# A change to a kernel

A Trainium2 kernel in Tile. Each change is traced through the code before it is run; then its result is given, and at the end why.

## The inputs

From the reference program:

~~~python
D_MODEL = 1024
BATCH = 1
SEQ = 256
DEPTH = 2
N_MIXERS = 4
N_PER_MIXER = tuple((DEPTH - m + N_MIXERS - 1) // N_MIXERS for m in range(N_MIXERS))
PLE_DIM = 256
ROPE_THETA = 10000.0
EPS = 1e-6
Q_BLOCK = 128
D_FF = (-((-8 * D_MODEL) // 3) + 255) // 256 * 256
GLA_HEADS = 4
GLA_DK = D_MODEL // 2
GLA_DV = D_MODEL
GLA_HK = GLA_DK // GLA_HEADS
GLA_HV = GLA_DV // GLA_HEADS
GLA_RANK = 16
GLA_TAU = 16.0
GLA_CHUNK = 64
GLA_IN = 2 * GLA_DK + 2 * GLA_DV + 2 * GLA_RANK
DIFF_HEAD_DIM = 64
DIFF_HEADS = D_MODEL // (2 * DIFF_HEAD_DIM)
DIFF_IN = 3 * D_MODEL
SSD_D_INNER = 2 * D_MODEL
SSD_HEAD_DIM = 64
SSD_HEADS = SSD_D_INNER // SSD_HEAD_DIM
SSD_GROUPS = 8
SSD_STATE = 128
SSD_CONV = 5
SSD_CHUNK = 128
SSD_CONV_DIM = SSD_D_INNER + 2 * SSD_GROUPS * SSD_STATE
SSD_IN = SSD_D_INNER + SSD_CONV_DIM + 2 * SSD_HEADS
DIL_PAIRS = ((128, 1), (512, 4), (2048, 16))
DIL_GROUPS = len(DIL_PAIRS)
DIL_HEADS = 16
DIL_HEAD_DIM = 64
DIL_WIDTH = DIL_HEADS * DIL_HEAD_DIM
def setup_inputs(seed=0):
    out = dict(first_inputs(seed))
    for name, value in second_inputs(seed + 1).items():
        if name != "x":
            out[name + "_2"] = value
    return out
def setup_inputs(seed=0):
    import zlib
    import numpy as np
    out = dict(_drawn_inputs(seed))
    spreads = {}
    factors = {'ple_norm': 4.369,
     'gla_b_gate_f': 8.0,
     'gla_b_gate_b': 8.0,
     'diff_lam_q1': 4.683,
     'diff_lam_k1': 6.922,
     'diff_lam_q2': 3.745,
     'diff_lam_k2': 6.36,
     'norm_g_2': 4.069,
     'q_norm_g_2': 8.0,
     'k_norm_g_2': 8.0}
    for name, (base, spread) in spreads.items():
        noise = np.random.default_rng([zlib.crc32(name.encode()), seed]).standard_normal(out[name].shape)
        drawn = base * np.exp(spread * noise) if base else spread * noise
        out[name] = jnp.asarray(drawn.astype(out[name].dtype))
    for name, factor in factors.items():
        out[name] = (out[name] * factor).astype(out[name].dtype)
    return out
~~~

## The kernel

This version passes the check below. Parts that the changes do not touch are left out, as marked.

~~~python
# ... lines 1 to 5 stand in the diff
import concourse.tile as tile
from concourse import mybir
from concourse._compat import with_exitstack
F32 = mybir.dt.float32
F32R = mybir.dt.float32r
I32 = mybir.dt.int32
AF = mybir.ActivationFunctionType
ALU = mybir.AluOpType
AX = mybir.AxisListType
P = 128
D = 1024
KT = D // P
T = 256
FF = 2816
# ... lines 20 to 26 stand in the diff
SMALL = {}
_off = 0
for _name, _n in (
# ... lines 30 to 36 left out
for _name, _n in (("gq", 128), ("gqs", 128), ("gk", 128), ("gks", 128), ("lam", 256)):
# ... lines 38 to 47 left out
def body(ctx: ExitStack, tc: tile.TileContext, a, out: bass.AP):
# ... lines 49 to 51 left out
    wraw = ctx.enter_context(tc.tile_pool(name="wraw", bufs=RAWS))
    whip = ctx.enter_context(tc.tile_pool(name="whip", bufs=AHEAD + 3))
    wlop = ctx.enter_context(tc.tile_pool(name="wlop", bufs=AHEAD + 2))
    hp = ctx.enter_context(tc.tile_pool(name="hp", bufs=8))
    xp = ctx.enter_context(tc.tile_pool(name="xp", bufs=8))
    sp = ctx.enter_context(tc.tile_pool(name="sp", bufs=2))
# ... lines 58 to 60 left out
    def t2(dt=F32):
        return sp.tile([P, 2, T], dt, tag="t2", name="t2", bufs=5)
    def t1(dt=F32):
        return sp.tile([P, T], dt, tag="t1", name="t1", bufs=5)
    def new_h():
        return hp.tile([P, 2, T], F32, tag="h", name="h")
    def new_x():
        return [xp.tile([P, 2, T], F32R, tag=n, name=n) for n in ("xh", "xl")]
    def bank():
        return psg.tile([P, 2, T], F32, tag="g", name="g")
    def pm():
        return psm.tile([P, 2, T], F32, tag="m", name="m")
    def bc2(t):
        return t[:, None, :].to_broadcast([P, 2, T])
# ... lines 75 to 82 stand in the diff
            raws[state["load"]] = raw
            state["load"] += 1
    def ahead():
        while True:
            load()
            u = state["hi"]
            if u < min(len(seq), now[0] + AHEAD + 2):
                key, j, k0, kn, c = seq[u]
                hi = whip.tile([P, CW // 2], F32R, tag="whi", name="whi")
                nc.scalar.copy(hi[:, :kn * c], raws[u][:, :kn * c])
                his[u] = hi
                state["hi"] += 1
            u = state["lo"]
            if u >= min(len(seq), now[0] + AHEAD + 1):
                break
            key, j, k0, kn, c = seq[u]
            hi = his.pop(u)
            lo = wlop.tile([P, CW // 2], F32R, tag="wlo", name="wlo")
            nc.vector.tensor_sub(lo[:, :kn * c], raws.pop(u)[:, :kn * c], hi[:, :kn * c].bitcast(F32))
            ready[u] = [(hi[:, k * c:(k + 1) * c], lo[:, k * c:(k + 1) * c]) for k in range(kn)]
            state["lo"] += 1
        load()
    def at(d, fn):
        side.setdefault(now[0] + d, []).append(fn)
    def turn(fn):
        ahead()
        for f in side.pop(now[0], []):
            f()
        fn(ready.pop(now[0]))
        now[0] += 1
    def mm3(ps, lh, ll, rh, rl, first, last, **kw):
        nc.tensor.matmul(ps, lh, rh, start=first, stop=False, **kw)
# ... lines 115 to 125 stand in the diff
                    ps = box["ps"]
                    for k, (wh, wl) in enumerate(ks):
                        xh, xl = xs[kk + k]
                        for s in range(2):
                            c = slice(s * P, (s + 1) * P)
                            ops = (xh[:, c], xl[:, c], wh, wl) if natural else (wh[:, c], wl[:, c], xh, xl)
                            mm3(ps[:, s], *ops, s + kk + k == 0, kk + k == total - 1, skip_group_check=True)
# ... lines 133 to 144 stand in the diff
        o, w = SMALL[name]
        return small[:, o + i:o + i + (n or w)]
    def cn(name):
# ... lines 148 to 153 left out
    def rsq(o, i, scale, bias, shape, nm):
        t = t1() if nm == "b" else sp.tile(shape, F32, tag="ln" + nm, name="ln")
        nc.scalar.activation(t, i, AF.Ln, bias=bias, scale=scale)
        nc.scalar.activation(o, t, AF.Exp, scale=-0.5)
    def split_into(hi, lo, src):
        nc.scalar.copy(hi, src)
        nc.vector.tensor_sub(lo, src, hi.bitcast(F32))
    class Norm:
        def __init__(self, gi, natural):
            self.gi, self.natural, self.xs, self.acc = gi, natural, [], None
        def part(self, i, h):
            xh, xl = new_x()
            for j in range(2):
                g = sm("gain", self.gi * 8 + 2 * i + j, 1)
                nc.scalar.activation(xh[:, j], h[:, j], AF.Copy, scale=g)
# ... lines 169 to 184 stand in the diff
            self.rb = sp.tile([P, T], F32, tag="rb", name="rb")
            if self.natural:
# ... lines 187 to 191 left out
            rsq(self.rb, ps[:, 0], 1.0 / D, eps_c, [P, T], "b")
            if self.natural:
                pv = psn[:, :8].rearrange("p (t c) -> p t c", c=4)[:, :, 0]
                self.rn = sp.tile([P, 2], F32, tag="rn", name="rn")
                rsq(self.rn, pv, 1.0 / D, eps_c, [P, 2], "n")
                self.ev = sp.tile([P, 2], F32, tag="ev", name="ev")
                nc.vector.tensor_scalar(self.ev, pv, EPS / D, EPS * EPS, op0=ALU.mult, op1=ALU.add)
    norms = [Norm(0, True), Norm(1, False), Norm(2, False), Norm(3, True), Norm(4, False), Norm(5, False),
             Norm(6, False), Norm(7, True)]
    hs = [[] for _ in range(9)]
    proj, hpj = {}, {}
    def give(p, h):
        i = len(hs[p])
        hs[p].append(h)
# ... lines 206 to 208 left out
        norms[p].part(i, h)
        if p in (2, 5):
            n = new_h()
# ... lines 212 to 229 stand in the diff
        def load():
            pT = t2()
            nc.sync.dma_start(pT, a["pT"][:, layer])
            xh, xl = [sp.tile([P, 2, T], F32R, tag="px", name="px") for _ in range(2)]
            split_into(xh, xl, pT)
            xs.extend((xh[:, k], xl[:, k]) for k in range(2))
        def evac(ps):
            t = hp.tile([P, 2, T], F32, tag="pj", name="pj", bufs=4)
            nc.scalar.activation(t, ps, AF.Copy, scale=0.5)
            proj[layer].append(t)
        def fn(ks):
            for i in range(2):
                ps = bank()
                for k in range(2):
                    wh, wl = ks[2 * i + k]
                    for s in range(2):
                        c = slice(s * P, (s + 1) * P)
                        mm3(ps[:, s], wh[:, c], wl[:, c], *xs[k], s + k == 0, k == 1, skip_group_check=True)
                at(1, lambda ps=ps: evac(ps))
        return load, [(("ple_p", layer, 4 * i, 4, 256), fn) for i in range(2)]
    def ple_plan(layer):
        p = 3 * layer + 2
# ... lines 252 to 267 stand in the diff
        S = SimpleNamespace(act=[])
        def done(ps, f):
            g = t1()
            nc.vector.tensor_mul(g, ps[:, 0], N.rb)
            sg = t1()
            nc.scalar.activation(sg, g, AF.Silu)
            def rest():
                t3 = t1()
                nc.vector.tensor_mul(t3, sg, ps[:, 1])
                if f < 8:
                    if f % 2 == 0:
                        S.spare = new_x()
                    ah, al = S.spare[0][:, f % 2], S.spare[1][:, f % 2]
                else:
                    ah, al = [S.fp.tile([P, T], F32R, tag=n, name=n, bufs=FT - 8) for n in ("ah", "al")]
# ... lines 283 to 290 stand in the diff
            with tc.tile_pool(name=f"ff{layer}", bufs=1) as S.fp:
                yield
        return woven(ins) + [u for c in outs for u in c], room
    def gla_plan():
        N = norms[0]
        xs = N.xs
        H, C = 4, 64
        S = SimpleNamespace(og=[], la={}, b={}, ab={}, q3={}, kk={}, kd={}, st={}, S={}, on={}, rr={}, o={})
        load, proj_u = proj_units(0)
        def z_fn(ks, half):
            if half == 0:
                S.psz = bank()
            for k, (wh, wl) in enumerate(ks):
# ... lines 304 to 310 stand in the diff
            Z = S.gp.tile([96, T], F32R, name="Z")
# ... lines 312 to 325 stand in the diff
            la = S.gp.tile([P, H, T], F32, tag="la", name="la", bufs=2)
            ab = S.gp.tile([P, H, T], F32, tag="gb", name="ab", bufs=1)
            for hh in range(2):
                ps = pm()
                for j in range(2):
                    h = 2 * hh + j
                    nc.tensor.matmul(ps[:, j], S.G[:, d * 512 + h * P:d * 512 + (h + 1) * P], S.Z,
                                     start=True, stop=True)
                for j in range(2):
                    h = 2 * hh + j
                    b = sm("bgate", d * 4 + h, 1)
                    nc.scalar.activation(ab[:, h], ps[:, j], AF.Abs, bias=b)
                    nc.vector.tensor_scalar(la[:, h], ps[:, j], b, 0.0, op0=ALU.add, op1=ALU.min)
            S.la[d], S.ab[d] = la, ab
        def soft(d):
            ab = S.ab[d]
            nc.scalar.activation(ab, ab, AF.Exp, scale=-1.0)
            nc.scalar.activation(ab, ab, AF.Ln, bias=one_c)
        def scan(d):
            la = S.la[d]
            nc.vector.tensor_sub(la, la, S.ab[d])
            b = S.gp.tile([P, 1024], F32, tag="b", name="b", bufs=2).rearrange("p (x c) -> p x c", c=C)
            for h in range(H):
                nc.vector.tensor_tensor_scan(b[:, 4 * h:4 * h + 4].rearrange("p x c -> p (x c)"),
                                             S.rmask.rearrange("p x c -> p (x c)"), la[:, h], 0.0,
                                             ALU.mult, ALU.add)
            S.b[d] = b
        def ends():
            b = S.b[1]
            e = S.la[1].rearrange("p h (n c) -> p (h n) c", c=C)
            nc.vector.tensor_sub(e, b, e)
            nc.vector.tensor_sub(e, b[:, :, C - 1:C].to_broadcast([P, 16, C]), e)
        def decay(d):
# ... lines 359 to 361 left out
            nc.scalar.activation(ep, e, AF.Exp, scale=1.0 / 16.0)
            dc = S.gp.tile([P, H, 4], F32, tag="dc", name="dc", bufs=2)
            nc.scalar.activation(dc.rearrange("p h n -> p (h n)"), b[:, :, C - 1], AF.Exp, scale=1.0 / 16.0)
            nc.scalar.activation(e, e, AF.Exp, scale=-1.0 / 16.0)
# ... lines 366 to 378 left out
        def keys(d):
            K = S.gp.tile([P, 16, C], F32, tag="kk", name="kk", bufs=2)
            nc.vector.tensor_mul(K, S.k.rearrange("p h (n c) -> p (h n) c", c=C), S.en)
            kdt = t2().rearrange("p a (b c) -> p (a b) c", c=P).rearrange("p h (n c) -> p h n c", c=C)
            nc.vector.tensor_mul(kdt, K.rearrange("p (h n) c -> p h n c", n=4)[:, :, 2 * d:2 * d + 2],
                                 S.dd[:, :, :, None].to_broadcast([P, H, 2, C]))
            S.kk[d] = K
            def trans():
                ps = pm().rearrange("p a (b c) -> p (a b) c", c=P)
                for h in range(H):
                    nc.tensor.transpose(ps[:, h], kdt[:, h].rearrange("p n c -> p (n c)"), ident)
# ... lines 390 to 396 stand in the diff
                if q:
                    S.q = t
                else:
                    S.k = t
            t = S.q if q else S.k
            nc.vector.scalar_tensor_tensor(t[:, 2 * i:2 * i + 2], ps, P ** -0.5 if q else 1.0, bc2(N.rb),
                                           op0=ALU.mult, op1=ALU.mult)
        def v_done(ps, i):
            if i == 0:
                S.v = [S.gp.tile([P, 1024], F32, tag="b", name="v", bufs=2) for _ in range(2)]
            for t in range(2):
                nc.scalar.activation(S.v[t][:, i * 256:(i + 1) * 256], ps[:, t], AF.Copy, scale=N.rn[:, t:t + 1])
        def scores(h):
            if h == 0:
                S.stt = S.gp.tile([P, 8, P], F32, tag="gb", name="st", bufs=1)
            for t in range(2):
                ps = pm()
                for d in range(2):
                    nc.tensor.matmul(
                        ps[:, d, :192],
                        S.kk[d].rearrange("p (m n) c -> p m (n c)", n=2)[:, 2 * h + t],
                        S.q3[d][:, 2 * h + t].rearrange("p n c -> p (n c)"), start=True, stop=True)
                s = S.stt[:, 2 * h + t]
                nc.scalar.copy(s[0:C], ps[0:C, 0, 0:2 * C])
                nc.scalar.copy(s[C:P], ps[C:P, 1, C:3 * C])
                nc.vector.copy_predicated(s[0:C, 0:C], cn("dmask")[0:C].bitcast(I32), ps[0:C, 1, 0:C])
                nc.vector.copy_predicated(s[C:P, C:P], cn("dmask")[C:P].bitcast(I32), ps[C:P, 0, 2 * C:3 * C])
                S.st[h, t] = s
        def states(h):
            ps = pm()
            for d in range(2):
                nc.tensor.matmul(ps[:, d], S.kd[d][:, h], S.v[d][:, h * 256:(h + 1) * 256], start=True, stop=True)
            if h % 2 == 0:
                S.s2 = S.gp.tile([P, 2, 2, T], F32, tag="la", name="S", bufs=2)
            S.S[h] = S.s2[:, h % 2]
            nc.scalar.copy(S.S[h], ps)
        def outs(h):
# ... lines 434 to 443 left out
            sq = t2()
            nc.scalar.activation(sq, ps, AF.Square)
            s2 = t1()
            nc.vector.tensor_add(s2, sq[:, 0], sq[:, 1])
            def norm():
# ... lines 449 to 451 left out
                rsq(rbo, pq, 1.0 / 256, eps_c, [P, T], "b")
                if h % 2 == 0:
                    S.o4 = S.gp.tile([P, 2, 2, T], F32, tag="kk", name="on", bufs=2)
                S.on[h] = S.o4[:, h % 2]
# ... lines 456 to 462 stand in the diff
            rr = S.r4[:, h % 2]
            nc.vector.tensor_mul(rr, ps, bc2(N.rb))
            def silu():
                nc.scalar.activation(rr, rr, AF.Silu)
            def rest():
                o2 = t2()
                nc.vector.tensor_mul(o2, S.on[h], rr)
# ... lines 470 to 482 stand in the diff
        for j in range(4):
# ... lines 484 to 490 stand in the diff
            with tc.tile_pool(name="gla", bufs=1) as S.gp:
                graw = S.gp.tile([96, 1024], F32, tag="ep", name="graw", bufs=1)
                nc.sync.dma_start(graw, a["gla_g"])
                nc.sync.dma_start(const, a["const"])
                def prepare():
# ... lines 496 to 498 left out
                    S.rmask = S.gp.tile([P, 4, C], F32, name="rmask")
                    nc.vector.memset(S.rmask, 1.0)
# ... lines 501 to 510 stand in the diff
        sq = t2()
        nc.scalar.activation(sq, ps, AF.Square)
        ss = sp.tile([P, 2, 4], F32, tag="ss8", name="ss8")
        nc.vector.tensor_reduce(ss, sq.rearrange("p t (u c) -> p t u c", c=64), axis=AX.X, op=ALU.add)
        ms = sp.tile([P, 2, 4], F32, tag="ms8", name="ms8")
        nc.vector.scalar_tensor_tensor(ms, ss, 1.0 / 64, N.ev[:, :, None].to_broadcast([P, 2, 4]),
                                       op0=ALU.mult, op1=ALU.add)
        rsq(r, ms, 1.0, 0.0, [P, 2, 4], "8")
    def trans_split(dst, src, scale=None):
        ps = pm()
        for c in range(2):
            for t in range(2):
                nc.tensor.transpose(ps[:, c, t * P:(t + 1) * P], src[:, t, c * P:(c + 1) * P], ident)
        if scale is None:
            split_into(dst[0], dst[1], ps)
        else:
            nc.scalar.activation(dst[0], ps, AF.Copy, scale=scale)
            nc.vector.scalar_tensor_tensor(dst[1], ps, scale, dst[0].bitcast(F32),
                                           op0=ALU.mult, op1=ALU.subtract)
# ... lines 530 to 533 left out
    def diff_plan():
        N = norms[3]
        S = SimpleNamespace(og=[], rq={}, qT={}, kT={}, aT={}, tabs={}, el={}, pr={}, sc={})
        load, proj_u = proj_units(1)
        def tmp(tag, bufs, dt=F32):
            return S.gp.tile([P, 2, T], dt, tag=tag, name=tag, bufs=bufs)
        def prepare():
# ... lines 541 to 544 left out
            rot = [tmp("e", 4).rearrange("p a b -> p (a b)") for _ in range(2)]
            for i in range(2):
                nc.sync.dma_start(rot[i], a["rot"][:, i])
            for nm in ("q", "k"):
                for ti, (tb, g) in enumerate((("cos", "g" + nm), ("sin", "g" + nm + "s"))):
                    t = S.gp.tile([P, 4, P], F32, name=nm + tb)
# ... lines 551 to 553 left out
                    S.tabs[nm, tb] = t
            S.v = S.gp.tile([P, 2, 1024], F32, name="v")
            def lam():
# ... lines 557 to 563 left out
                S.nlam = S.gp.tile([P, 1], F32, name="nlam")
                nc.vector.tensor_sub(S.nlam, le[:, 1:2], le[:, 0:1])
# ... lines 566 to 572 stand in the diff
            nc.vector.tensor_mul(m1, ps, S.tabs[nm, "cos"].rearrange("p (t h) c -> p t (h c)", t=2))
            m2v = m2.rearrange("p t (u s c) -> p (t u) s c", s=2, c=32)
            pw = ps.rearrange("p t (u s c) -> p (t u) s c", s=2, c=32)
            tv = S.tabs[nm, "sin"].rearrange("p x (u s c) -> p (x u) s c", s=2, c=32)
            for s in range(2):
                nc.vector.tensor_mul(m2v[:, :, s], pw[:, :, 1 - s], tv[:, :, s])
            ro = tmp("ro", 2)
            nc.gpsimd.tensor_add(ro, m1, m2)
            head_rms(ps, N, r)
            hi, lo = tmp(nm + "h", 2, F32R), tmp(nm + "l", 2, F32R)
            if nm == "k":
                nc.vector.tensor_mul(units64(ro), units64(ro), per64(r))
                S.kT[i] = (hi, lo)
            else:
                sc = S.gp.tile([P, 2, 2, 4], F32, tag="rqs", name="rqs", bufs=3)
                nc.vector.tensor_scalar(sc[:, 0], r, 0.125, None, op0=ALU.mult)
# ... lines 589 to 601 stand in the diff
        def scores(h):
            i, hl = divmod(h, 2)
            (qh, ql), (kh, kl) = S.qT[i], S.kT[i]
            l = S.gp.tile([P, 2, 2], F32, tag="l", name="l", bufs=3)
            pr = []
            for c in range(2):
                r0 = slice(64 * c, 64 * c + 64)
                ps = pm()
                for t in range(2):
                    mm3(ps[:, t], qh[r0, hl, t * P:(t + 1) * P], ql[r0, hl, t * P:(t + 1) * P],
                        kh[r0, hl], kl[r0, hl], True, True)
                mx = sp.tile([P, 2], F32, tag="mx", name="mx")
                nc.vector.tensor_reduce(mx, ps, axis=AX.X, op=ALU.max)
                nb = sp.tile([P, 2], F32, tag="nb", name="nb")
                nc.vector.tensor_mul(nb, mx, S.rq[i][:, 1, :, 2 * hl + c])
                e = tmp("e", 4)
                for t in range(2):
                    nc.scalar.activation(e[:, t], ps[:, t], AF.Exp, bias=nb[:, t:t + 1],
                                         scale=S.rq[i][:, 0, t, 2 * hl + c:2 * hl + c + 1],
                                         accum_out=l[:, c, t:t + 1])
                pr.append(e)
            S.pr[h] = pr, l
        def mix(h):
            pr, l = S.pr.pop(h)
            i, hl = divmod(h, 2)
            if hl == 0:
                S.el[i] = S.gp.tile([P, 2, 2], F32, tag="el", name="el", bufs=3)
            w = S.gp.tile([P, 2], F32, tag="w", name="w", bufs=2)
            nc.vector.reciprocal(w, l[:, 1])
            nc.vector.tensor_mul(w, w, l[:, 0])
            nc.vector.tensor_scalar(w, w, S.nlam, None, op0=ALU.mult)
            nc.vector.scalar_tensor_tensor(S.el[i][:, :, hl], l[:, 0], EPS, l[:, 0], op0=ALU.mult, op1=ALU.mult)
            for t in range(2):
                nc.vector.scalar_tensor_tensor(pr[0][:, t], pr[1][:, t], w[:, t:t + 1], pr[0][:, t],
                                               op0=ALU.mult, op1=ALU.add)
            S.sc[h] = pr[0]
        def turned(h):
            m = S.sc.pop(h)
            ps = pm()
            for t in range(2):
                for k in range(2):
                    nc.tensor.transpose(ps[:, k, t * P:(t + 1) * P], m[:, t, k * P:(k + 1) * P], ident)
            aT = tmp("aT", 4)
            nc.scalar.copy(aT, ps)
            S.aT[h] = aT
        def pv(i):
            ps = pm().rearrange("p t (j c) -> p t j c", c=P)
            for t in range(2):
                for j in range(2):
                    h = 2 * i + j
                    for k in range(2):
                        nc.tensor.matmul(ps[:, t, j], S.aT[h][:, k, t * P:(t + 1) * P],
                                         S.v[:, k, h * P:(h + 1) * P], start=k == 0, stop=k == 1)
            sq = t2()
            nc.scalar.activation(sq, ps.rearrange("p t j c -> p t (j c)"), AF.Square)
            ss = sp.tile([P, 2, 2], F32, tag="ss4", name="ss4")
            nc.vector.tensor_reduce(ss, sq.rearrange("p t (j c) -> p t j c", c=P), axis=AX.X, op=ALU.add)
            ms = sp.tile([P, 2, 2], F32, tag="ms4", name="ms4")
            nc.vector.scalar_tensor_tensor(ms, ss, 1.0 / P, S.el[i], op0=ALU.mult, op1=ALU.add)
            ro = sp.tile([P, 2, 2], F32, tag="ro4", name="ro4")
            rsq(ro, ms, 1.0, 0.0, [P, 2, 2], "4")
            on = t2()
            nc.vector.tensor_mul(on.rearrange("p t (j c) -> p (t j) c", c=P), ps.rearrange("p t j c -> p (t j) c"),
                                 ro.rearrange("p t j -> p (t j)")[:, :, None].to_broadcast([P, 4, P]))
            def last():
# ... lines 667 to 688 stand in the diff
        S = SimpleNamespace(ys=[], c2={})
        def cx(ps, i):
            if i == 0:
                S.rb2 = S.gp.tile([P, T], F32, name="rb2")
                nc.vector.tensor_mul(S.rb2, N.rb, N.rb)
            cs = t1()
            nc.vector.tensor_mul(cs, ps[:, 0], S.rb2)
            u = S.gp.tile([P, T + 2], F32, tag="u", name="u", bufs=2)
# ... lines 697 to 699 left out
            c0 = S.gp.tile([P, T], F32, tag="c0", name="c0", bufs=2)
            nc.scalar.activation(c0, u[:, 0:T], AF.Copy, scale=cw[:, 0:1])
            def rest():
                c1 = t1()
                nc.vector.scalar_tensor_tensor(c1, u[:, 1:T + 1], cw[:, 1:2], c0, op0=ALU.mult, op1=ALU.add)
                c2 = S.gp.tile([P, T], F32, tag="c2", name="c2", bufs=2)
                nc.vector.scalar_tensor_tensor(c2, u[:, 2:T + 2], cw[:, 2:3], c1, op0=ALU.mult, op1=ALU.add)
                S.c2[i] = c2
            at(1, rest)
        def bz(ps, i):
            zr = t1()
            nc.vector.tensor_mul(zr, ps[:, 1], N.rb)
            sz = t1()
            nc.scalar.activation(sz, zr, AF.Silu)
            def rest():
                y1 = t1()
                nc.vector.tensor_mul(y1, S.c2[i], ps[:, 0])
                y2 = t1()
                nc.vector.tensor_mul(y2, y1, sz)
                if i % 2 == 0:
                    S.y = new_x()
                yh, yl = S.y[0][:, i % 2], S.y[1][:, i % 2]
                split_into(yh, yl, y2)
                S.ys.append((yh, yl))
# ... lines 724 to 736 stand in the diff
        def tmp(tag, bufs, dt=F32):
            return S.gp.tile([P, 2, T], dt, tag=tag, name=tag, bufs=bufs)
        def prepare():
            S.alibi = S.gp.tile([P, 384], F32, name="alibi")
            nc.sync.dma_start(S.alibi, a["alibi"])
            S.gg = S.gp.tile([P, 1], F32, name="gg")
            nc.vector.tensor_mul(S.gg, sm("qg"), sm("kg"))
            nc.vector.tensor_scalar(S.gg, S.gg, 0.125, None, op0=ALU.mult)
            S.v = S.gp.tile([P, 2, 1024], F32, name="v")
            S.ls = S.gp.tile([P, 2, 16], F32, name="ls")
        def qk_done(ps, i, nm):
            r = sp.tile([P, 2, 4], F32, tag="r" + nm, name="r" + nm)
            head_rms(ps, N, r)
            n = tmp("n", 2)
# ... lines 751 to 762 stand in the diff
        def scores(h):
            i, hl = divmod(h, 4)
            pr_, r0 = hl // 2, slice(64 * (hl % 2), 64 * (hl % 2) + 64)
            (qh, ql), (kh, kl) = S.qT[i], S.kT[i]
            ps = pm().rearrange("p a b -> p (a b)")
            for t in range(2):
                n = P * (t + 1)
                mm3(ps[:, t * P:t * P + n], qh[r0, pr_, t * P:(t + 1) * P], ql[r0, pr_, t * P:(t + 1) * P],
                    kh[r0, pr_, :n], kl[r0, pr_, :n], True, True)
            s = S.gp.tile([P, 384], F32, tag="sc", name="sc", bufs=2)
            nc.vector.scalar_tensor_tensor(s, S.alibi, 2.0 ** (-(h + 1) / 2.0), ps[:, :384],
                                           op0=ALU.mult, op1=ALU.add)
# ... lines 775 to 781 stand in the diff
        def turned(h):
            pr = S.pr.pop(h)
# ... lines 784 to 790 stand in the diff
            rl = S.gp.tile([P, 2, 4], F32, tag="rl", name="rl", bufs=2)
            nc.vector.reciprocal(rl, S.ls[:, :, 4 * i:4 * i + 4])
            ps = pm()
            for t in range(2):
                for j in range(4):
                    h = 4 * i + j
                    blocks = [(0, 0)] if t == 0 else [(1, 0), (2, 1)]
                    for n, (b, k) in enumerate(blocks):
# ... lines 799 to 802 left out
            def trans():
                pt = pm()
                for c in range(2):
                    for t in range(2):
# ... lines 807 to 813 stand in the diff
            def silu():
                nc.scalar.activation(rr, rr, AF.Silu)
            def rest():
                o2 = t2()
                nc.vector.tensor_mul(o2, S.oT[i], rr)
# ... lines 819 to 837 stand in the diff
            with tc.tile_pool(name="moba", bufs=1) as S.gp:
# ... lines 839 to 860 stand in the diff
        for f in side.pop(now[0], []):
            f()
        now[0] += 1
def _cols(w, groups):
    k = w.shape[0] // P
    out = []
    for g in groups:
        part = np.concatenate([w[:, s:e] for s, e in g], axis=1)
        out.append(part.reshape(k, P, -1).transpose(1, 0, 2).reshape(P, -1))
    return np.ascontiguousarray(np.stack(out))
def _run(lo, hi, step=256):
    return [[(c, c + step)] for c in range(lo, hi, step)]
def _part(v):
    return np.asarray(v).reshape(-1, P).T
def _consts():
# ... lines 876 to 884 left out
    ang = np.arange(T, dtype=np.float32)[:, None] * inv[None, :].astype(np.float32)
# ... lines 886 to 891 left out
    k0 = np.arange(P)[None, :]
    k1 = np.arange(T)[None, :]
    d0 = np.where(k0 <= q, (k0 - q).astype(np.float32), np.float32(-1e33))
# ... lines 895 to 897 left out
def _arrays(i):
    r = {}
    f = {k: np.asarray(v) for k, v in i.items()}
    r["xT"] = np.ascontiguousarray(f["x"][0].T.reshape(KT, P, T).transpose(1, 0, 2))
# ... lines 902 to 926 left out
    ffn_i, ffn_o, ple_g, ple_p = [], [], [], []
    for layer in range(2):
# ... lines 929 to 932 left out
        for n, (k0, k1) in enumerate(((0, 8), (8, 16), (16, 22))):
# ... lines 934 to 969 left out
~~~

## The check

Each version is built for the chip and then run in the instruction-level simulator with its race detector on. The run must end, and the outputs must be finite and agree with the reference within bounds. A version can fail by a data race, a semaphore race, a deadlock, NaN or inf, wrong values, a read of memory that it has not written, or a refusal by the build. The simulator fills memory that was never written with NaN and refuses most reads of bytes that still belong to an earlier tile. Tile gives a tile its slot at its first write; tiles of one tag take their slots in the order in which the code first writes them, while other ready work may be reordered; a deadlock over slots is found when the kernel is built.

## Change 1, to the kernel above

~~~diff
--- before.py
+++ after.py
@@ -1,5 +1,5 @@
 import math
-from contextlib import ExitStack, contextmanager, nullcontext
+from contextlib import ExitStack, contextmanager
 from types import SimpleNamespace
 import numpy as np
 import concourse.bass as bass
@@ -20,7 +20,7 @@
 FT = FF // P
 EPS = 1e-6
 CW = 2048
-KH = 4
+PLE = 8
 AHEAD = 3
 RAWS = 4
 LAMBDA_INIT = 0.8 - 0.6 * math.exp(-0.3)
@@ -75,8 +75,8 @@
     seq, now, side = [], [0], {}
     state = {"load": 0, "hi": 0, "lo": 0}
     raws, his, ready = {}, {}, {}
-    def load():
-        while state["load"] < min(len(seq), state["lo"] + RAWS):
+    def load(limit=RAWS):
+        while state["load"] < min(len(seq), state["lo"] + limit):
             key, j, k0, kn, c = seq[state["load"]]
             raw = wraw.tile([P, CW // 2], F32, tag="raw", name="raw")
             nc.sync.dma_start(raw[:, :kn * c], a[key][j, :, k0 * c:(k0 + kn) * c])
@@ -115,11 +115,11 @@
         nc.tensor.matmul(ps, lh, rl, start=False, stop=False, **kw)
         nc.tensor.matmul(ps, ll, rh, start=False, stop=last, **kw)
     def gemm(pieces, xs, done, natural=False):
-        total = sum(n for _, _, n in pieces)
+        total = sum(sum(u) for _, _, u in pieces)
         box, units, base = {}, [], 0
-        for key, j, kt in pieces:
-            for k0 in range(0, kt, KH):
-                kn = min(KH, kt - k0)
+        for key, j, sizes in pieces:
+            k0 = 0
+            for kn in sizes:
                 def fn(ks, kk=base + k0, kn=kn):
                     if kk == 0:
                         box["ps"] = bank()
@@ -133,12 +133,13 @@
                     if kk + kn == total:
                         at(1, lambda: done(ps))
                 units.append(((key, j, k0, kn, 256), fn))
-            base += kt
+                k0 += kn
+            base += k0
         return units
-    def woven(chunks):
-        c0, c1 = chunks[:2]
-        r = [u for p in zip(c0, c1) for u in p]
-        return r + [u for c in chunks[2:] for u in c]
+    HALVES, TAIL = (4, 4), (4, 2, 2)
+    def woven(chunks, n=2):
+        r = [u for p in zip(*chunks[:n]) for u in p]
+        return r + [u for c in chunks[n:] for u in c]
     small = cp.tile([P, NSMALL], F32, name="small")
     const = cp.tile([P, NCONST], F32, name="const")
     def sm(name, i=0, n=None):
@@ -169,16 +170,20 @@
                 nc.vector.scalar_tensor_tensor(xl[:, j], h[:, j], g, xh[:, j].bitcast(F32),
                                                op0=ALU.mult, op1=ALU.subtract)
                 self.xs.append((xh[:, j], xl[:, j]))
-            if i == 0:
+            if i == 3:
+                self.s = sp.tile([P, T], F32, tag="ssum", name="ssum", bufs=1)
+                nc.vector.tensor_add(self.s, self.acc[:, 0], self.acc[:, 1])
+                sq = sp.tile([P, 2, T], F32, tag="sq", name="sq")
+                nc.scalar.activation(sq, h, AF.Square)
+                for j in range(2):
+                    nc.vector.tensor_add(self.s, self.s, sq[:, j])
+            elif i == 0:
                 self.acc = sp.tile([P, 2, T], F32, tag="acc", name="acc", bufs=1)
                 nc.scalar.activation(self.acc, h, AF.Square)
             else:
                 sq = sp.tile([P, 2, T], F32, tag="sq", name="sq")
                 nc.scalar.activation(sq, h, AF.Square)
                 nc.gpsimd.tensor_add(self.acc, self.acc, sq)
-            if i == 3:
-                self.s = sp.tile([P, T], F32, tag="ssum", name="ssum", bufs=1)
-                nc.vector.tensor_add(self.s, self.acc[:, 0], self.acc[:, 1])
         def fin(self):
             ps = pm()
             nc.tensor.matmul(ps[:, 0], ones, self.s, start=True, stop=True)
@@ -212,18 +217,25 @@
             nc.gpsimd.tensor_add(n, h, proj[p // 3][i])
             hpj[p, i] = n
         if i == 3:
-            at(2, norms[p].fin)
+            at(3 if p in (3, 6) else 2, norms[p].fin)
     def add_h(p, ps, rb=None):
-        h, n = hs[p][len(hs[p + 1])], new_h()
+        i = len(hs[p + 1])
+        h, n = hs[p][i], new_h()
         if rb is None:
             nc.vector.tensor_add(n, ps, h)
-        else:
+        elif i < 3:
             t = t2()
             nc.vector.tensor_mul(t, ps, bc2(rb))
             nc.vector.tensor_add(n, t, h)
+        else:
+            t = t2()
+            for j in range(2):
+                nc.vector.tensor_mul(t[:, j], ps[:, j], rb)
+                nc.vector.tensor_add(n[:, j], t[:, j], h[:, j])
         give(p + 1, n)
     def out_chunks(key, og, p, rb=lambda: None):
-        return [gemm([(key, i, KT)], og, lambda ps: add_h(p, ps, rb())) for i in range(4)]
+        return woven([gemm([(key, i, TAIL if i < 3 else HALVES)], og, lambda ps: add_h(p, ps, rb()))
+                      for i in range(4)], 3)
     def proj_units(layer):
         proj[layer] = []
         xs = []
@@ -252,16 +264,26 @@
         N = norms[p]
         def done(ps, i):
             t, m = t2(), t2()
-            nc.vector.tensor_mul(t, ps, bc2(N.rb))
-            nc.scalar.activation(t, t, AF.Tanh, scale=0.5)
+            if i < 3:
+                nc.vector.tensor_mul(t, ps, bc2(N.rb))
+                nc.scalar.activation(t, t, AF.Tanh, scale=0.5)
+            else:
+                for j in range(2):
+                    nc.vector.tensor_mul(t[:, j], ps[:, j], N.rb)
+                    nc.scalar.activation(t[:, j], t[:, j], AF.Tanh, scale=0.5)
             def last():
-                nc.vector.tensor_mul(m, t, proj[layer][i])
                 n = new_h()
-                nc.vector.tensor_add(n, m, hpj[p, i])
+                if i < 3:
+                    nc.vector.tensor_mul(m, t, proj[layer][i])
+                    nc.vector.tensor_add(n, m, hpj[p, i])
+                else:
+                    for j in range(2):
+                        nc.vector.tensor_mul(m[:, j], t[:, j], proj[layer][i][:, j])
+                        nc.vector.tensor_add(n[:, j], m[:, j], hpj[p, i][:, j])
                 give(p + 1, n)
-            last() if i == 3 else at(1, last)
-        return woven([gemm([("ple_g", layer * 4 + i, KT)], N.xs, lambda ps, i=i: done(ps, i))
-                      for i in range(4)]), None
+            at(1, last) if i < 3 else last()
+        return woven([gemm([("ple_g", layer * 4 + i, HALVES)], N.xs, lambda ps, i=i: done(ps, i))
+                      for i in range(4)])
     def ffn_plan(layer):
         p = 3 * layer + 1
         N = norms[p]
@@ -283,8 +305,8 @@
                 split_into(ah, al, t3)
                 S.act.append((ah, al))
             at(1, rest)
-        ins = [gemm([("ffn_i", layer * FT + f, KT)], N.xs, lambda ps, f=f: done(ps, f)) for f in range(FT)]
-        outs = [gemm([("ffn_o", (layer * 4 + i) * 3 + c, n) for c, n in enumerate((8, 8, 6))], S.act,
+        ins = [gemm([("ffn_i", layer * FT + f, HALVES)], N.xs, lambda ps, f=f: done(ps, f)) for f in range(FT)]
+        outs = [gemm([("ffn_o", (layer * 4 + i) * 3 + c, n) for c, n in enumerate((HALVES, HALVES, (4, 2)))], S.act,
                      lambda ps: add_h(p, ps, N.rb)) for i in range(4)]
         @contextmanager
         def room():
@@ -304,7 +326,7 @@
                 kk = 4 * half + k
                 mm3(S.psz[:96, 0], wh, wl, *xs[kk], kk == 0, kk == KT - 1)
             if half == 1:
-                at(2, z_done)
+                at(3, z_done)
         def z_done():
             zr = t1()[:96]
             nc.vector.tensor_mul(zr, S.psz[:96, 0], N.rb[:96])
@@ -312,14 +334,13 @@
             nc.scalar.copy(Z, zr)
             nc.vector.tensor_sub(Z[64:96], zr[64:96], Z[64:96].bitcast(F32))
             S.Z = Z
-            at(1, lambda: gate(0))
-            at(2, lambda: soft(0))
-            at(3, lambda: (scan(0), gate(1)))
-            at(4, lambda: soft(1))
-            at(5, lambda: scan(1))
-            at(6, lambda: decay(0))
-            at(9, lambda: keys(0))
-            at(8, lambda: ends())
+            at(2, lambda: gate(0))
+            at(3, lambda: soft(0))
+            at(4, lambda: (scan(0), gate(1)))
+            at(5, lambda: soft(1))
+            at(6, lambda: (scan(1), decay(0)))
+            at(7, ends)
+            at(8, lambda: keys(0))
             at(9, lambda: decay(1))
             at(10, lambda: keys(1))
         def gate(d):
@@ -390,7 +411,7 @@
                 kn = S.gp.tile([P, H, P], F32, tag="kn", name="kn", bufs=2)
                 nc.scalar.copy(kn, ps)
                 S.kd[d] = kn
-            at(1, trans)
+            at(2, trans)
         def qk_done(ps, i, q):
             if i == 0:
                 t = S.gp.tile([P, H, T], F32, tag="qk", name="qk", bufs=2)
@@ -456,7 +477,7 @@
                 for j in range(2):
                     nc.vector.scalar_tensor_tensor(S.on[h][:, j], ps[:, j], sm("gout", j, 1), rbo,
                                                    op0=ALU.mult, op1=ALU.mult)
-            at(1, norm)
+            at(2, norm)
         def r_done(ps, h):
             if h % 2 == 0:
                 S.r4 = S.gp.tile([P, 2, 2, T], F32, tag="qk", name="rr", bufs=2)
@@ -470,13 +491,13 @@
                 oh, ol = new_x()
                 split_into(oh, ol, o2)
                 S.og += [(oh[:, j], ol[:, j]) for j in range(2)]
-            if now[0] < S.base + 24:
-                at(S.base + 24 - now[0], silu)
+            if now[0] < S.base + 26:
+                at(S.base + 26 - now[0], silu)
             else:
                 silu()
-            at(max(1, S.base + 25 - now[0]), rest)
+            at(S.base + (27, 27, 28, 29)[h] - now[0], rest)
         def chunk(j, done, natural=False):
-            return gemm([("gla_i", j, KT)], xs, done, natural)
+            return gemm([("gla_i", j, HALVES)], xs, done, natural)
         units = [(("gla_z", 0, 4 * i, 4, 96), lambda ks, i=i: z_fn(ks, i)) for i in range(2)]
         for j in range(4):
             units += chunk(j, lambda ps, j=j: qk_done(ps, j % 2, j < 2))
@@ -484,7 +505,7 @@
             units += chunk(4 + j, lambda ps, j=j: v_done(ps, j), True)
         for j in range(4):
             units += chunk(8 + j, lambda ps, j=j: r_done(ps, j))
-        units += proj_u + woven(out_chunks("gla_o", S.og, 0))
+        units += proj_u + out_chunks("gla_o", S.og, 0)
         @contextmanager
         def room():
             S.base = now[0]
@@ -501,10 +522,10 @@
                     nc.vector.memset(S.rmask[:, :, 0:1], 0.0)
                 at(2, prepare)
                 for h in range(H):
-                    at(15 + h, lambda h=h: scores(h))
-                    at(16 + h, lambda h=h: states(h))
-                    at(18 + h, lambda h=h: outs(h))
-                at(25, load)
+                    at(16 + h, lambda h=h: scores(h))
+                    at(18 + h, lambda h=h: states(h))
+                    at(20 + h, lambda h=h: outs(h))
+                at(23, load)
                 yield
         return units, room
     def head_rms(ps, N, r):
@@ -566,7 +587,7 @@
                 nc.vector.tensor_scalar(S.nlam, S.nlam, -LAMBDA_INIT, None, op0=ALU.add)
                 S.gs = S.gp.tile([P, 1], F32, name="gs")
                 nc.vector.tensor_scalar(S.gs, sm("gsub"), 1.0 - LAMBDA_INIT, None, op0=ALU.mult)
-            at(4, lam)
+            at(PLE + 4, lam)
         def qk_done(ps, i, nm):
             r = sp.tile([P, 2, 4], F32, tag="r" + nm, name="r" + nm)
             m1, m2 = tmp("m", 2), tmp("m", 2)
@@ -589,13 +610,14 @@
                 nc.vector.tensor_scalar(sc[:, 1], r, -0.125, None, op0=ALU.mult)
                 S.rq[i] = sc
                 S.qT[i] = (hi, lo)
-            at(1, lambda: trans_split((hi, lo), ro))
+            at(2, lambda: trans_split((hi, lo), ro))
             if nm == "k":
-                at(2, lambda: scores(2 * i))
-                at(3, lambda: (scores(2 * i + 1), mix(2 * i)))
-                at(4, lambda: (turned(2 * i), mix(2 * i + 1)))
-                at(5, lambda: turned(2 * i + 1))
-                at((7, 9, 9, 6)[i], lambda: pv(i))
+                at(3, lambda: scores(2 * i))
+                at(4, lambda: (scores(2 * i + 1), mix(2 * i)))
+                at(5, lambda: mix(2 * i + 1))
+                at(6, lambda: turned(2 * i))
+                at(7, lambda: turned(2 * i + 1))
+                at((11, 13, 11, 9)[i], lambda: pv(i))
         def v_done(ps, i):
             for t in range(2):
                 nc.scalar.activation(S.v[:, t, i * 256:(i + 1) * 256], ps[:, t], AF.Copy, scale=N.rn[:, t:t + 1])
@@ -667,22 +689,22 @@
                 oh, ol = new_x()
                 trans_split((oh, ol), on, S.gs)
                 S.og += [(oh[:, j], ol[:, j]) for j in range(2)]
-            at(1, last)
+            at(2, last)
         def q(i):
-            return gemm([("diff_i", i, KT)], N.xs, lambda ps: qk_done(ps, i, "q"), True)
+            return gemm([("diff_i", i, HALVES)], N.xs, lambda ps: qk_done(ps, i, "q"), True)
         def k(i):
-            return gemm([("diff_i", 4 + i, KT)], N.xs, lambda ps: qk_done(ps, i, "k"), True)
+            return gemm([("diff_i", 4 + i, HALVES)], N.xs, lambda ps: qk_done(ps, i, "k"), True)
         def v(i):
-            return gemm([("diff_i", 8 + i, KT)], N.xs, lambda ps: v_done(ps, i), True)
-        units = woven([q(0), k(0), q(1), k(1), v(0), q(2), k(2), v(1), q(3), k(3), v(2), v(3)])
-        units += proj_u + woven(out_chunks("diff_o", S.og, 3))
+            return gemm([("diff_i", 8 + i, HALVES)], N.xs, lambda ps: v_done(ps, i), True)
+        units = woven([q(0), k(0), q(1), k(1), q(2), k(2), v(0), q(3), k(3), v(1), v(2), v(3)])
+        units += proj_u + out_chunks("diff_o", S.og, 3)
         @contextmanager
         def room():
             with tc.tile_pool(name="diff", bufs=1) as S.gp:
                 prepare()
-                at(22, load)
+                at(PLE + 22, load)
                 yield
-        return units, room
+        return ple_plan(0) + units, room
     def conv_plan():
         p = 6
         N = norms[p]
@@ -724,13 +746,13 @@
             at(1, rest)
         chunks = []
         for i in range(8):
-            chunks.append(gemm([("conv_i", 2 * i, KT)], N.xs, lambda ps, i=i: cx(ps, i)))
-            chunks.append(gemm([("conv_i", 2 * i + 1, KT)], N.xs, lambda ps, i=i: bz(ps, i)))
+            chunks.append(gemm([("conv_i", 2 * i, HALVES)], N.xs, lambda ps, i=i: cx(ps, i)))
+            chunks.append(gemm([("conv_i", 2 * i + 1, HALVES)], N.xs, lambda ps, i=i: bz(ps, i)))
         @contextmanager
         def room():
             with tc.tile_pool(name="conv", bufs=1) as S.gp:
                 yield
-        return woven(chunks) + woven(out_chunks("conv_o", S.ys, p, lambda: N.rb)), room
+        return ple_plan(1) + woven(chunks) + out_chunks("conv_o", S.ys, p, lambda: N.rb), room
     def moba_plan():
         N = norms[7]
         S = SimpleNamespace(og=[], qT={}, kT={}, pT={}, oT={}, pr={})
@@ -751,12 +773,12 @@
             nc.vector.tensor_mul(units64(n), units64(ps), per64(r))
             hi, lo = tmp(nm + "h", 2, F32R), tmp(nm + "l", 2, F32R)
             (S.qT if nm == "q" else S.kT)[i] = (hi, lo)
-            at(1, lambda: trans_split((hi, lo), n, S.gg if nm == "k" else None))
+            at(2, lambda: trans_split((hi, lo), n, S.gg if nm == "k" else None))
             if nm == "k":
                 for hl in range(4):
-                    at(2 + hl, lambda h=4 * i + hl: scores(h))
-                    at(3 + hl, lambda h=4 * i + hl: turned(h))
-                at((7, 9, 9, 7)[i], lambda: pv(i))
+                    at(3 + hl, lambda h=4 * i + hl: scores(h))
+                    at(5 + hl, lambda h=4 * i + hl: turned(h))
+                at(10, lambda: pv(i))
         def v_done(ps, i):
             for t in range(2):
                 nc.scalar.activation(S.v[:, t, i * 256:(i + 1) * 256], ps[:, t], AF.Copy, scale=N.rn[:, t:t + 1])
@@ -775,7 +797,7 @@
             mx = sp.tile([P, 3], F32, tag="mx3", name="mx3")
             nc.vector.tensor_reduce(mx, s.rearrange("p (b c) -> p b c", c=P), axis=AX.X, op=ALU.max, negate=True)
             nc.vector.tensor_tensor(mx[:, 1:2], mx[:, 1:2], mx[:, 2:3], op=ALU.min)
-            pr = S.gp.tile([P, 384], F32, tag="pr3", name="pr3", bufs=2)
+            pr = S.gp.tile([P, 384], F32, tag="pr3", name="pr3", bufs=3)
             nc.scalar.activation(pr[:, :P], s[:, :P], AF.Exp, bias=mx[:, 0:1], accum_out=S.ls[:, 0, h:h + 1])
             nc.scalar.activation(pr[:, P:], s[:, P:], AF.Exp, bias=mx[:, 1:2], accum_out=S.ls[:, 1, h:h + 1])
             S.pr[h] = pr
@@ -784,7 +806,7 @@
             pt = pm().rearrange("p a b -> p (a b)")
             for b in range(3):
                 nc.tensor.transpose(pt[:, b * P:(b + 1) * P], pr[:, b * P:(b + 1) * P], ident)
-            aT = S.gp.tile([P, 3, P], F32, tag="aT", name="aT", bufs=6)
+            aT = S.gp.tile([P, 3, P], F32, tag="aT", name="aT", bufs=4)
             nc.scalar.copy(aT.rearrange("p b c -> p (b c)"), pt[:, :384])
             S.pT[h] = aT
         def pv(i):
@@ -807,7 +829,7 @@
                         nc.tensor.transpose(pt[:, c, t * P:(t + 1) * P], o1[:, t, c * P:(c + 1) * P], ident)
                 S.oT[i] = tmp("oT", 4)
                 nc.scalar.copy(S.oT[i], pt)
-            at(1, trans)
+            at(2, trans)
         def z_done(ps, i):
             rr = tmp("rr", 3)
             nc.vector.tensor_mul(rr, ps, bc2(N.rb))
@@ -819,19 +841,19 @@
                 oh, ol = new_x()
                 split_into(oh, ol, o2)
                 S.og += [(oh[:, j], ol[:, j]) for j in range(2)]
-            if now[0] < S.base + 26:
-                at(S.base + 26 - now[0], silu)
+            if now[0] < S.base + 27:
+                at(S.base + 27 - now[0], silu)
             else:
                 silu()
-            at(max(1, S.base + 29 - now[0]), rest)
+            at(S.base + (29, 30, 31, 34)[i] - now[0], rest)
         def chunk(j, done, natural=True):
-            return gemm([("moba_i", j, KT)], N.xs, done, natural)
+            return gemm([("moba_i", j, HALVES)], N.xs, done, natural)
         q = [chunk(i, lambda ps, i=i: qk_done(ps, i, "q")) for i in range(4)]
         k = [chunk(4 + i, lambda ps, i=i: qk_done(ps, i, "k")) for i in range(4)]
         v = [chunk(8 + i, lambda ps, i=i: v_done(ps, i)) for i in range(4)]
         z = [chunk(12 + i, lambda ps, i=i: z_done(ps, i), False) for i in range(4)]
         units = woven([q[0], k[0], q[1], k[1], v[0], q[2], k[2], v[1], q[3], k[3], v[2], v[3]] + z)
-        units += woven(out_chunks("moba_o", S.og, 7))
+        units += out_chunks("moba_o", S.og, 7)
         @contextmanager
         def room():
             S.base = now[0]
@@ -839,22 +861,20 @@
                 prepare()
                 yield
         return units, room
-    plans = [gla_plan(), ffn_plan(0), ple_plan(0), diff_plan(), ffn_plan(1), ple_plan(1), conv_plan(), moba_plan()]
+    plans = [gla_plan(), ffn_plan(0), diff_plan(), ffn_plan(1), conv_plan(), moba_plan()]
     for units, _ in plans:
         seq.extend(spec for spec, _ in units)
     nc.vector.memset(ones, 1.0)
     nc.vector.memset(cst[:, 0:1], EPS)
     nc.vector.memset(cst[:, 1:2], 1.0)
     nc.sync.dma_start(small, a["small"])
-    x0 = []
     for i in range(4):
         h = new_h()
         nc.sync.dma_start(h, a["xT"][:, 2 * i:2 * i + 2, :])
-        x0.append(h)
-    for h in x0:
         give(0, h)
+        load(i + 1)
     for units, room in plans:
-        with room() if room else nullcontext():
+        with room():
             for _, fn in units:
                 turn(fn)
     while side:
~~~

### Trace

1. Hunks in order.
- Import: `nullcontext` goes; `KH` goes and `PLE = 8` comes.
- `load(limit)` alters how many `raw` tiles are fetched.
- `gemm` takes explicit unit sizes; `woven(chunks, n)` zips n chunks.
- `Norm.part` folds i == 3 into `ssum`; `fin` moves to +3 for p 3 and 6.
- `add_h` and ple `done` work by halves for i == 3.
- `out_chunks` weaves three chunks (three open `g` banks).
- gla: z, gate, keys, scores, states, outs and `rest` offsets move.
- diff: offsets and chunk order move, and ple_plan(0) is prefixed. conv: ple_plan(1) is prefixed.
- moba: offsets move, `pr3` goes 2→3, `aT` 6→4.
- Start: `give` and `load(i + 1)` are interleaved.

2. `gemm`: HALVES gives k0 = 0, 4, and `base += k0` adds 8. ffn_o gives 8+8+6 = 22 = FT, the same cuts KH made. TAIL gives kk = 0, 4, 6; `kk + kn == total` holds at 6+2. `kk=base + k0` is bound by default argument. kn*c is at most 1024, which fits CW // 2.

3. Startup: `load(1..4)` with lo = 0 fetches at most four raws, equal to RAWS, and `seq` is already filled. `small` is loaded before `give` reads `gain`. This closes.

4. Norm: at i == 3 `acc` holds squares 0 to 2; `s` is both acc halves plus both `sq` halves, so the sum is complete. `fin` at +3: the last ple `done` runs at turn 8 of the diff room, so `fin` lands at 11. q(0) has units 8 and 10, so its `done` is also at 11, but was registered at 10, after `fin`. `rb`, `rn` and `ev` therefore exist. In conv, `cx` of chunk 0 likewise follows `fin` at 11.

5. ple inside diff: four HALVES chunks are 8 units, equal to PLE. `proj[0]` is filled in gla, while `proj_units(1)` resets only `proj[1]`. The first ple `done` is at turn 3 and `fin` of norm 2 at 2. In the `h` tag of 8 slots, hpj0 is read by `last(0)` before hs3_1 is written. All plans now carry a room, so the missing `nullcontext` is not needed.

6. gla (base 0). z ends at unit 1, so `z_done` is at 4 (`fin` at 2). gate0 6, soft0 7, scan0 and gate1 8, soft1 9, scan1 and decay0 10, ends 11, keys0 12, decay1 13, keys1 14, trans 14 and 16. k chunks finish at 8 and 10, before keys0. scores run 16–19, states 18–21, outs 20–23, norm 22–25. kd[1] is set at 16 and read at 18.
Tag `b`, bufs 2: `v_done(0)` runs at 12 and writes v[1] into the slot of b[1], which `decay(1)` reads at 13. Is this a deadlock? The ScalarE write to v[1] must wait, but the printed lines of `decay(1)` need only la[1] and b[1], ready since 11, and nothing of v. Other ready work may be reordered ahead of the stalled write, so the slot is freed. The omitted lines of `decay` are not decided here.

7. gla tail: r_done at 20, 22, 24, 26; rest at 27, 27, 28, 29, offsets 7, 5, 4, 3, all positive. Out units: 28–30 use xs 0–3, 31–33 use 4–5, 34–36 use 6–7; og has 4, 6, 8 entries by 27, 28, 29. `s2` is held two turns: at turn 22 three `s2` live beside the `rsq` temporary, within t1's five even if `rbo` is one.

8. diff, relative to unit 8. k done at 4, 8, 12, 18; v done at 14, 20, 22, 24; pv at 15, 21, 23, 27, each after its v. e, bufs 4: h2's two at 11 follow `turned(0)` at 10, the last read of h0's; h3's at 12 follow `turned(1)` at 11. aT, bufs 4: h4 at 18 follows pv(0) at 15, and h6 at 24 follows pv(1) at 21. el, bufs 3: el[3] at 22 follows pv(0). qh: q2 at 12 follows scores(1) at 8. ro: q1's at 6 reuses q0's, read at 5. last runs at 17, 23, 25, 29; out reads xs 0–3 at 26, 4–5 at 29, 6–7 at 32. Nothing is read early.

9. conv: `bz(7)` done at 40, rest 41; out units start at 40 with xs 0–3 and reach xs 6–7 at 46. Good.

10. moba: k done at 4, 8, 14, 20; trans_split +2, scores +3 to +6, turned +5 to +8, pv +10 = 14, 18, 24, 30; v done 10, 16, 22, 24. pr3, bufs 3: pr(3) at 10 reuses pr(0), read at 9. aT, bufs 4: turned 0–3 at 9–12, then `turned(4)` at 13, while pv(0), the reader of the first slot, comes at 14. This is a second inversion. pv(0) needs aT 0–3, v part 0 and an `m` bank. Between them stand turned(4)'s `pt`, which stays held, and scores(6)'s `ps`, which VectorE frees without touching aT. With at least two `m` banks, pv(0) proceeds, frees aT 0–3, and the copy follows. At turn 14, pv(0) was registered before turned(5). Later heads leave gaps: 19 follows 18, and 25 follows 24. The pool's size line is not shown, so this rests on two banks there.

11. moba tail: z_done at 26, 28, 30, 32; rest offsets 3, 2, 1, 2, none zero, so no callback is lost behind `side.pop`. oT is ready at 16, 20, 26, 32, before 29, 30, 31, 34. rr(3) at 32 reuses rr(0), read at 29. Out reads xs 6–7 at 38.

12. Three open `g` banks: c0, c1, c2 close at 35, 36, 37 in gla, and c3 opens at 37 after all three are evacuated. Three banks suffice; the count is in an omitted line. The Trainium skill gives eight banks, each `[P, 2, T]` F32 tile filling one, so three for `g` leaves room for the others.

13. Half-tile operations use F32 SBUF and PSUM operands on VectorE and ScalarE, one PSUM input each, which is legal. moba's space falls by one 1.5 KiB tile; diff's pool opens only after the ffn pool has closed.

14. No wrong read or lost callback was found. The riskiest access is turned(4)'s write into `aT` with bufs 4; it closes because `at(10, lambda: pv(i))` depends on nothing behind that write. A build deadlock, should the scheduler or the bank count not allow the two inversions, is the remaining risk. The forecast is a pass.

Verdict before the run: it passes the check (chance of passing: 77 in 100).

### Result

The version deadlocked.

~~~text
DeadlockException: Deadlock detected!
Tile v_619 (needed by I-621, InstActivation from kernel.py::429) is waiting for a slot of tag 'b' of pool 'gla' (bufs=2); all of that tag's slots are held by b_534, v_618.
Tile raw_692 (needed by I-693, InstDMACopy from kernel.py::82) is waiting for a slot of tag 'raw' (without tag= or offset=, a tile's tag is its name) of pool 'wraw' (bufs=4); all of that tag's slots are held by raw_531, raw_580, raw_612, raw_651.
If the tiles on a line above must be live at the same time, raise bufs= for their tag or give some of them another tag.
  line 985, in kernel: with tile.TileContext(nc) as tc:
~~~

## Trying a fix

`v_619`, first written by an InstActivation, waits for a slot of tag `b`, held by `b_534` and `v_618`. Both `v` tiles are written in `v_done(0)` at turn 12, after `keys(0)`. The first can take b[0]'s slot; the second needs b[1]'s, so `b_534` is b[1]. The change moved `z_done` from 3 to 4 but kept `at(9, lambda: decay(1))`, so b[1]'s last reader moved from 12 to 13, behind that write. Its Exp activations share ScalarE with the waiting write, as do the copies out of `raw`, which likely explains `raw_692`. A repair must put `decay(1)` before `v_done(0)` and after `keys(0)`: offset 8 does so without a third 4 KiB slot. In moba, `turned(4)` at 13 likewise precedes `pv(0)` at 14 with four `aT` slots; a fifth closes it.

~~~diff
--- before.py
+++ after.py
@@ -342,5 +342,5 @@
             at(7, ends)
             at(8, lambda: keys(0))
-            at(9, lambda: decay(1))
+            at(8, lambda: decay(1))
             at(10, lambda: keys(1))
         def gate(d):
@@ -807,5 +807,5 @@
             for b in range(3):
                 nc.tensor.transpose(pt[:, b * P:(b + 1) * P], pr[:, b * P:(b + 1) * P], ident)
-            aT = S.gp.tile([P, 3, P], F32, tag="aT", name="aT", bufs=4)
+            aT = S.gp.tile([P, 3, P], F32, tag="aT", name="aT", bufs=5)
             nc.scalar.copy(aT.rearrange("p b c -> p (b c)"), pt[:, :384])
             S.pT[h] = aT
~~~

At turn 12 the order becomes `keys(0)`, `decay(1)`, `v_done(0)`, as before the change, so both `b` slots are freed by earlier code. Three `pr3` and five `aT` tiles equal the former two and six in space. The main risk is a second fault hidden behind this one: `norm` now follows `outs` by two turns, so three held banks plus its own may be wanted at once, and the pool sizes for `m` and `g` are in left-out lines. A pass is more likely than not. Chance of passing: 77 in 100.

The patched version passed the check.

The run confirms that the build now finds slots and that the check passes; the patched version was not run on a chip. The patch cures the fault, giving up the change's one-turn gap between `keys(0)` and `decay(1)` and one `aT` slot of its saving. "closes it" is not proven for moba: no run tested the fifth slot alone or showed four to fail, and the lines of `pv` that would read `aT` are left out. That `decay(1)` must follow `keys(0)` also rests on left-out lines of `decay`, which presumably set the `S.en` and `S.dd` that `keys` reads.

## Why change 1 failed

The rule, from the code and the message: a write that wants a slot while all of its tag's slots are held waits for the last reader of one of them, so, where no other slot of the tag comes free, a reader placed behind that write in the code builds only if it can be reordered ahead of it. Here it was not. The printed lines do not show why; that both are on ScalarE is the likely reason. Before the change the two shared turn 12, and order of registration protected them: `decay(1)` was entered in the turn of `z_done`, 3, and `v_done(0)` only at 11. The left-over offset of 9 took that away.

On a chip. The build stops while the instructions are being ordered, so no program exists and nothing reaches a chip.

The trace in hindsight. Step 6 computed the exact inversion and then dropped it with "Other ready work may be reordered ahead of the stalled write, so the slot is freed". That a ready instruction may move does not show that this one will. Both `v_done` and the `dc` line of `decay` issue through `nc.scalar.activation`, and the weight path goes to the same engine through `nc.scalar.copy(hi[:, :kn * c], raws[u][:, :kn * c])`; the engine was never compared. Counting the kernel before the change would have shown that the order had been right there.

Step 14 ranked moba's `aT` as the riskiest, above this one. There the blocked copy is ScalarE's and the reader of the slots, in lines of `pv` that are left out, is probably TensorE. The patched version gives `aT` a fifth slot, so its run does not show whether four would have built.

To carry over. When a base offset of scheduled callbacks moves, recount for each shared tag whether the last reader of the old tile still precedes the first write of the new one, above all where both run on one engine; do not count on reordering to rescue an inversion.
